# A change to a kernel

A Trainium2 kernel in Tile. Each change is traced through the code before it is run; then its result is given, and at the end why.

## The inputs

From the reference program:

~~~python
D_MODEL = 1024
BATCH = 1
SEQ = 512
DEPTH = 2
HEAD_DIM = 64
N_Q_HEADS = 8
N_KV_HEADS = 2
GQA_GROUP = N_Q_HEADS // N_KV_HEADS
ATTN_WIDTH = N_Q_HEADS * HEAD_DIM
KV_WIDTH = N_KV_HEADS * HEAD_DIM
N_CONV_GROUPS = 8
CONV_WIDTH = N_CONV_GROUPS * HEAD_DIM
MIX_WIDTH = ATTN_WIDTH + CONV_WIDTH
CONV_K = 3
WINDOW = 128
BLOCK = 128
D_FF = 2816
NORM_EPS = 1e-6
Q_END = ATTN_WIDTH
K_END = Q_END + KV_WIDTH
V_END = K_END + KV_WIDTH
CB_END = V_END + CONV_WIDTH
CC_END = CB_END + CONV_WIDTH
CH_END = CC_END + CONV_WIDTH
IN_WIDTH = CH_END
kernel_name = "hybrid_macaron_swa_shortconv"
_drawn_inputs = setup_inputs
def setup_inputs(seed: int = 0) -> dict:
    key = jax.random.key(seed)
    ks = jax.random.split(key, 20)
    f32 = jnp.float32
    def w(k, shape, fan_in):
        return jax.random.normal(k, shape, f32) * (fan_in ** -0.5)
    def gain(k, shape):
        return 1.0 + 0.05 * jax.random.normal(k, shape, f32)
    return {
        "x": jax.random.normal(ks[0], (BATCH, SEQ, D_MODEL), f32),
        "ffn1_norm": gain(ks[1], (DEPTH, D_MODEL)),
        "ffn1_wg": w(ks[2], (DEPTH, D_MODEL, D_FF), D_MODEL),
        "ffn1_wu": w(ks[3], (DEPTH, D_MODEL, D_FF), D_MODEL),
        "ffn1_wd": w(ks[4], (DEPTH, D_FF, D_MODEL), D_FF),
        "mix_norm": gain(ks[5], (DEPTH, D_MODEL)),
        "w_in": w(ks[6], (DEPTH, D_MODEL, IN_WIDTH), D_MODEL),
        "conv_w": w(ks[7], (DEPTH, CONV_K, CONV_WIDTH), CONV_K),
        "attn_sink": 0.5 * jax.random.normal(ks[8], (DEPTH, N_Q_HEADS), f32),
        "w_out": w(ks[9], (DEPTH, MIX_WIDTH, D_MODEL), MIX_WIDTH),
        "ffn2_norm": gain(ks[10], (DEPTH, D_MODEL)),
        "ffn2_wg": w(ks[11], (DEPTH, D_MODEL, D_FF), D_MODEL),
        "ffn2_wu": w(ks[12], (DEPTH, D_MODEL, D_FF), D_MODEL),
        "ffn2_wd": w(ks[13], (DEPTH, D_FF, D_MODEL), D_FF),
        "final_norm": gain(ks[14], (D_MODEL,)),
    }
def setup_inputs(seed=0):
    import zlib
    import numpy as np
    out = dict(_drawn_inputs(seed))
    spreads = {}
    factors = {'attn_sink': 5.274}
    for name, (base, spread) in spreads.items():
        noise = np.random.default_rng([zlib.crc32(name.encode()), seed]).standard_normal(out[name].shape)
        drawn = base * np.exp(spread * noise) if base else spread * noise
        out[name] = __import__('jax').numpy.asarray(drawn.astype(out[name].dtype))
    for name, factor in factors.items():
        out[name] = (out[name] * factor).astype(out[name].dtype)
    return out
~~~

## The kernel

This version passes the check below. Parts that the changes do not touch are left out, as marked.

~~~python
from contextlib import ExitStack, nullcontext
import concourse.bass as bass
import concourse.tile as tile
from concourse import mybir
from concourse.masks import make_identity
from concourse._compat import with_exitstack
F32 = mybir.dt.float32
F32R = mybir.dt.float32r
BF16 = mybir.dt.bfloat16
U16 = mybir.dt.uint16
I32 = mybir.dt.int32
AF = mybir.ActivationFunctionType
ALU = mybir.AluOpType
P = 128
D = 1024
S = 512
DEPTH = 2
HD = 64
NH = 8
NKV = 2
FF = 2816
KC = D // P
NT = S // P
EPS = 1e-6
FAR = -3.0e38
H = S // 2
INNER = (
    ("p", 0), ("d", (0,)), ("w", 1), ("w", 3), ("w", 5), ("w", 7), ("w", 9), ("s", 1), ("s", 5),
    ("d", (9, 10)),
)
LAST = INNER[:-2] + (("e", 5),)
FORMS = ("a11", "a12", "s2", "s3", "s1", "a22", "s4")
END_FORMS = ("a11", "s2", "s3", "s1", "a12", "a22", "s4")
END_LOADS = ("a11", "s1", "s3", "a12", "a22")
END = (
    ("x", "b11", (0, 0, 1)), ("x", "t2", (1, 0, -1)), ("y", "t3", (1, 1, 1)), ("x", "t1", (1, 1, -1)),
    ("w", "b21", (0, 0, 1)), ("y", "t4", (1, 0, 1)), ("x", "b22", (0, 1, 1)),
)
SHARES = ((0, 0, 1), (0, 0, 1), (1, 0, -1), (1, 1, 1), (1, 1, -1), (1, 0, 1), (0, 1, 1))
SENT_AT = {3: (0, 0), 4: (1, 1), 5: (1, 0)}
BACK_AT = {4: ((0, 0), (0, 1)), 5: ((1, 0),)}
FINAL_AT = {4: (), 5: (4, 5)}
STREAM_BACK_AT = {9: 0, 11: 1, 16: 2, 18: 3}
SCORES_AT = (5, 6, 7, 8, 9, 10, 12, 13)
SEND_AT = {7: 1, 9: 3, 11: 5}
TURN_AT = (6, 9, 8, 11, 10, 13, 14, 15)
VALUES_AT = (7, 10, 9, 12, 11, 14, 15, 16)
WARM = 3
XT_TAGS = ("sc", "aux", "aux", "mm", "sc", "sc", "aux", "aux")
OPEN = 3
SPLIT_AHEAD = 2
LOAD_AHEAD = 4
CHAINS = (
    ("x", "b11", True), ("w", "b21", True), ("x", "t2", False), ("y", "t3", True),
    ("x", "t1", False), ("y", "t4", False), ("x", "b22", False),
)
@with_exitstack
def trunk_kernel(
    ctx: ExitStack,
    tc: tile.TileContext,
    x: bass.AP,
    ffn1_norm: bass.AP,
    ffn1_wg: bass.AP,
    ffn1_wu: bass.AP,
    ffn1_wd: bass.AP,
    mix_norm: bass.AP,
    w_in: bass.AP,
    conv_w: bass.AP,
    attn_sink: bass.AP,
    w_out: bass.AP,
    ffn2_norm: bass.AP,
    ffn2_wg: bass.AP,
    ffn2_wu: bass.AP,
    ffn2_wd: bass.AP,
    final_norm: bass.AP,
    out: bass.AP,
):
    nc = tc.nc
    pe, act, dve = (mybir.EngineType.PE, mybir.EngineType.Activation, mybir.EngineType.DVE)
    const = ctx.enter_context(tc.tile_pool(name="const", bufs=1))
    xpool = ctx.enter_context(tc.tile_pool(name="xpool", bufs=1))
    wpool = ctx.enter_context(tc.tile_pool(name="wpool", bufs=1))
    work = ctx.enter_context(tc.tile_pool(name="work", bufs=1))
    ps = ctx.enter_context(tc.tile_pool(name="ps", bufs=1, space=bass.MemoryType.PSUM))
    def psum(tag, shape, name):
        return ps.tile(shape, F32, tag=tag, bufs={"mm": 4, "sc": 2, "aux": 2}[tag], name=name)
    def g2(name, dt=F32, shape=(P, S)):
        return work.tile(list(shape), dt, tag="g2", bufs=14, name=name)
    def g8(name, dt=F32R, shape=(P, 2, 2, S)):
        return work.tile(list(shape), dt, tag="g8", bufs=4, name=name)
    def parts_of(name):
        t = g8(name)
        return t[:, 0], t[:, 1]
    def stock(name, dt=F32, shape=(P, KC, P)):
        return wpool.tile(list(shape), dt, tag="raw", bufs=8, name=name)
    def form(name, dt=F32R, shape=(P, KC // 2, H)):
        return xpool.tile(list(shape), dt, tag="xf", bufs=14, name=name)
    def small(name, n=NT, dt=F32):
        return work.tile([P, n], dt, tag="small", bufs=16, name=name)
    def f32(ap):
        return ap.bitcast(F32)
    def words(ap):
        return ap.bitcast(U16).rearrange("p (n two) -> p two n", two=2)
    def lay_apart(src, name):
        halves = g2(f"halves_{name}", U16, (P, 2, S))
        nc.scalar.copy(halves, words(src))
        return halves
    zero = const.tile([P, S], BF16, name="zero")
    nc.vector.memset(zero, 0.0)
    idle = psum("sc", [P, S], "idle")
    def spin(n, into=idle):
        for _ in range(n):
            nc.tensor.matmul(into, zero[:, :P], zero, start=True, stop=True)
    spin(WARM)
    NROW = 16 + 2 * 16 + 24
    rows = [work.tile([n, P], F32, tag=f"rows{n}", bufs=1, name=f"rows{n}") for n in (16, NROW - 16)]
    sink = const.tile([P, DEPTH * NH], F32, name="sink")
    def load_rest():
        for i, w in enumerate((mix_norm, ffn2_norm)):
            nc.sync.dma_start(
                rows[1][16 * i : 16 * i + 16, :], w.rearrange("l (c p) -> (l c) p", p=P)
            )
        nc.sync.dma_start(rows[1][32:56, :], conv_w.rearrange("l k (c p) -> (l k c) p", p=P))
        nc.sync.dma_start(sink, attn_sink.rearrange("l h -> (l h)").partition_broadcast(P))
    ident = const.tile([P, P], F32, name="ident")
    make_identity(nc, ident)
    ones = const.tile([P, P], F32, name="ones")
    nc.gpsimd.memset(ones, 1.0)
    ones_r = const.tile([P, P], F32R, name="ones_r")
    nc.gpsimd.tensor_copy(ones_r, ones)
    par = const.tile([P, NROW], F32, name="par")
    def turn_rows(i):
        n = rows[i].shape[0]
        rp = psum("aux", [P, n], f"par_ps{i}")
        nc.tensor.transpose(rp, rows[i], ident[:n, :n])
        nc.scalar.copy(par[:, 16 * i : 16 * i + n], rp)
    def gain_of(i, c):
        at = 16 * (i % 3) + 8 * (i // 3) + c
        return par[:, at : at + 1]
    def conv_of(l, k, c):
        at = 48 + 12 * l + 4 * k + c
        return par[:, at : at + 1]
# ... lines 143 to 145 left out
    roomy = set()
    state = {"raw": 0, "split": 0, "group": 0, "late": None}
    def add_unit(*unit):
        units.append(unit)
        return len(units) - 1
    def rows_of(src, k0, kc, col, wide):
        return src[k0 * P : (k0 + kc) * P, col : col + wide].rearrange("(k p) n -> p k n", p=P)
    def load(r, n, a, b):
        src, k0, _, col, wide = units[n][0]
        nc.sync.dma_start(r[:, a:b, :], rows_of(src, k0 + a, b - a, col, wide))
    def need_raw(u):
        while state["raw"] <= min(u, len(units) - 1):
            n = state["raw"]
            _, _, kc, _, wide = units[n][0]
            name, shape = f"raw_{n}", (P, kc, wide)
            r = form(name, F32, shape) if n in roomy else stock(name, shape=shape)
            if n >= OPEN:
                load(r, n, 0, kc)
            for more in units[n][1:]:
                nc.gpsimd.dma_start(out=r, in_=rows_of(*more), accum_op=ALU.add)
            raw_of[n] = r
            state["raw"] += 1
    def split(hi, lo, raw, eng=nc.vector):
        return nc.scalar.copy(hi, raw), eng.tensor_sub(lo, raw, f32(hi))
    def split_far(hi, lo, raw):
        nc.scalar.activation(lo, raw, AF.Copy, scale=-1.0)
        nc.scalar.copy(hi, raw)
        return nc.gpsimd.dma_start(out=f32(lo), in_=raw, accum_op=ALU.add)
    def need_split(g):
        while state["split"] <= min(g, len(order) - 1):
# ... lines 176 to 204 left out
            hi = wpool.tile(shape, F32R, tag="wh", bufs=3, name=f"wh_{n}")
            lo = wpool.tile(shape, F32R, tag="wl", bufs=3, name=f"wl_{n}")
# ... lines 207 to 230 left out
    def take_split(ahead=SPLIT_AHEAD):
        n = state["group"]
        state["group"] += 1
        need_split(n + ahead)
        return n, *split_of.pop(n)
    def group(rhs, between=None, own=None, order=range(KC), tag="mm"):
        n, hi, lo = own or take_split()
        acc = psum(tag, [P, S], f"acc_{n}")
        order = order[: len(rhs)]
        first, last = order[0], order[-1]
        late = n == OPEN
# ... lines 242 to 252 left out
    def abreast(kc):
        return max(1, KC // kc) if kc in (2, 4) else 1
    def level(n, hi, lo, rhs, wide):
        accs = [psum("mm", [P, S], f"acc_{n}_{j}") for j in range(wide)]
        cols = [slice(j * P, (j + 1) * P) for j in range(wide)]
        for k, (xh, xl) in enumerate(rhs):
            for j in range(wide):
                nc.tensor.matmul(accs[j], hi[:, k, cols[j]], xh, start=k == 0, stop=False)
                nc.tensor.matmul(accs[j], lo[:, k, cols[j]], xh, start=False, stop=False)
            for j in range(wide):
                nc.tensor.matmul(
                    accs[j], hi[:, k, cols[j]], xl, start=False, stop=k + 1 == len(rhs)
                )
        return accs
    def halves_of(n, wide, last):
        blocks = list(range(0, n, wide))
        return blocks[len(blocks) // 2 :] + blocks[: len(blocks) // 2] if last else blocks
    def down(rhs, fresh=False, last=False):
        wide = abreast(len(rhs))
        for c in halves_of(KC, wide, last):
            n, hi, lo = take_split()
            if fresh and c == 0:
                yield from enumerate(level(n, hi, lo, rhs, wide))
                continue
            for j in range(wide):
                cols = slice(j * P, (j + 1) * P)
                own = (f"{n}_{j}", hi[:, :, cols], lo[:, :, cols])
                tag = ("sc", "sc", "aux", "aux")[j] if fresh else "mm"
                yield c + j, group(rhs, own=own, tag=tag)
    def plan():
        def cols(src, k0, kc, n, how=None, last=False):
            wide = abreast(kc)
            for b in halves_of(n, wide, last):
                order.append((add_unit((src, k0, kc, b * P, wide * P)), how))
        def plain(wg, wu, b):
            for w in (wg, wu):
                for j in range(2):
                    order.append((add_unit((w, 0, KC, (2 * b + j) * P, P)), None))
        def seven(at, how):
            u = len(units)
            for what in (((0, 0),), ((1, 0), (1, 1)), ((0, 1),), ((1, 0), (0, 0)), ((1, 1),)):
                for h in range(2):
                    add_unit(*(at(o, j, h) for o, j in what))
            order.extend((u, (what, h, how(what, h))) for what in FORMS for h in range(2))
# ... lines 297 to 336 left out
    MIX_COLS = (2, 0, 1, 5, 7, 3, 6, 8, 4)
    plan()
    xpair = [xpool.tile([P, 2, S], F32, tag=f"x{c}", name=f"x{c}") for c in range(KC // 2)]
    xs = [xpair[c // 2][:, c % 2, :] for c in range(KC)]
    eps = const.tile([P, 1], F32, name="eps")
    nc.gpsimd.memset(eps, EPS)
    def newton(out, guess, mean):
        nc.vector.tensor_mul(out, guess, guess)
        nc.vector.scalar_tensor_tensor(mean, mean, -0.5, out, op0=ALU.mult, op1=ALU.mult)
        nc.vector.scalar_tensor_tensor(out, mean, 1.5, guess, op0=ALU.add, op1=ALU.mult)
    class Norm:
        def __init__(self, i):
            self.i = i
            self.h = [None] * KC
            self.acc = None
            self.inv = None
            self.full = []
            self.seven = Seven(self.full, room_g8, f"{i}")
            self.make, self.forms = self.seven.make, self.seven.forms
            self.pairs = {}
            self.begun = set()
            self.order = range(KC)
        def take(self, c, src=None):
            xc = xs[c] if src is None else src
            g = gain_of(self.i, c)
            if c % 2 == 0:
                self.pair = [form(f"x{n}_{self.i}_{c}", shape=(P, 2, S)) for n in "hl"]
            hi, lo = (t[:, c % 2, :] for t in self.pair)
            self.h[c] = (hi, lo)
            nc.scalar.activation(hi, xc, AF.Copy, scale=g)
            nc.vector.scalar_tensor_tensor(lo, xc, g, f32(hi), op0=ALU.mult, op1=ALU.subtract)
        def square(self, c):
            if self.acc is None:
                self.acc = work.tile([P, S], F32, tag="nacc", bufs=1, name=f"nacc_{self.i}")
                nc.scalar.activation(self.acc, xs[c], AF.Square)
                return
            sq = work.tile([P, S], F32, tag="nsq", bufs=2, name=f"nsq_{self.i}_{c}")
            nc.scalar.activation(sq, xs[c], AF.Square)
            nc.vector.tensor_add(self.acc, self.acc, sq)
        def take_half(self, o, t):
# ... lines 377 to 390 left out
            if self.acc is None:
                self.acc = work.tile([P, S], F32, tag="nacc", bufs=1, name=f"nacc_{self.i}")
            acc = self.acc[:, at]
            for m in range(2 * o, 2 * o + 2):
                sq = work.tile([P, 2, H], F32, tag="nsq", bufs=2, name=f"nsq_{self.i}_{m}_{t}")
# ... lines 396 to 402 left out
        def parts(self):
            hi, lo = g2(f"sqh_{self.i}", F32R), g2(f"sql_{self.i}", F32R)
            split(hi, lo, self.acc)
            return hi, lo
        def groups(self, n, accs=()):
            accs = list(accs) or [group(self.h, order=self.order)]
            parts = None if self.inv else self.parts()
            while len(accs) < n:
                due = parts and len(accs) == 1
                accs.append(
                    group(self.h, lambda k, hi, lo: due and k == 2 and self.factors(parts))
                )
            return accs
        def factors(self, parts):
# ... lines 417 to 420 left out
            self.inv = work.tile([P, S], F32, tag="inv", bufs=2, name=f"inv_{i}")
# ... lines 422 to 427 left out
            newton(self.inv, r, v)
        def scale(self, halves=(0, 1)):
            for half in halves:
                self.full.append(g8(f"hf_{self.i}_{half}", F32, (P, KC // 2, S)))
                for c in range(4 * half, 4 * half + 4):
                    nc.vector.scalar_tensor_tensor(
                        self.full[half][:, c % 4, :],
                        xs[c],
                        gain_of(self.i, c),
                        self.inv,
                        op0=ALU.mult,
                        op1=ALU.mult,
                    )
    class Seven:
        def __init__(self, full, room, name, far=()):
            self.full, self.room, self.name, self.forms = full, room, name, {}
            self.far = far
# ... lines 445 to 487 left out
    def room_g8(name):
        t = g8(f"sums_{name}", F32, (P, 2, KC // 2, H))
        return t[:, 0], t[:, 1]
    def room_form(name):
        return [form(f"sum{n}_{name}", F32) for n in range(2)]
# ... lines 493 to 497 left out
    xin = [xin[n // 2][:, n % 2] for n in range(4)]
    def load_x(tp, c0, n, queue=nc.sync):
        half, j = divmod(c0, NT)
        queue.dma_start(
            xin[2 * half + tp][:, :, j * P : (j + n) * P],
            x[0, 2 * tp * P : 2 * (tp + 1) * P, c0 * P : (c0 + n) * P].rearrange(
                "(t p) d -> p t d", p=P
            ),
        )
# ... lines 507 to 526 left out
    tps = [None] * KC
    def turn_x(c):
        half, j = divmod(c, NT)
        tps[c] = psum(XT_TAGS[c], [P, S], f"xt_{c}")
        for t in range(NT):
            nc.tensor.transpose(
                tps[c][:, t * P : (t + 1) * P],
                xin[2 * half + t // 2][:, t % 2, j * P : (j + 1) * P],
                ident,
            )
    def copy_x(c, eng=nc.vector):
        (eng.copy if eng is nc.scalar else eng.tensor_copy)(xs[c], tps[c])
    def squares(n):
        for t in range(2):
            at = n // 2 * NT + n % 2 * 2 + t
            nc.scalar.activation(
                g2(f"xsq_{n}_{t}"), xin[n][:, t, :], AF.Square, accum_out=s8[:, at : at + 1]
            )
    first = [
        tuple(wpool.tile([P, KC, P], F32R, tag=f"w{p}", bufs=3, name=f"w{p}_{n}") for p in "hl")
# ... lines 547 to 549 left out
    def own(n, a, b):
        hi, lo = first[n]
        split(hi[:, a:b, :], lo[:, a:b, :], (r0, r1, r2)[n][:, a:b, :])
# ... lines 553 to 636 left out
    bias_f = const.tile([P, NH * P], F32, name="bias")
    bias = bias_f.bitcast(BF16).rearrange("p (h k) -> p h k", h=NH)
    def bias_steps():
        made = {}
        def masks():
            di = g2("dist_i", I32, (P, 2 * P))
            nc.gpsimd.iota(di, pattern=[[-1, 2 * P]], base=P, channel_multiplier=1)
            df = work.tile([P, 2 * P], F32, tag="nsq", bufs=2, name="dist")
            nc.vector.tensor_copy(df, di)
            m0 = work.tile([P, 2 * P], F32, tag="nsq", bufs=2, name="mask0")
            m1 = g2("mask1", F32, (P, 2 * P))
            nc.vector.tensor_scalar(m0, df, 0.0, FAR, op0=ALU.is_lt, op1=ALU.mult)
            nc.vector.tensor_scalar(m1, df, float(P), FAR, op0=ALU.is_ge, op1=ALU.mult)
            nc.vector.tensor_add(m0, m0, m1)
            made["m"] = df, m0
        def heads(*hs):
            df, m0 = made["m"]
            for h in hs:
                nc.vector.scalar_tensor_tensor(
                    bias[:, h, :], df, -(2.0 ** -(h + 1)), m0, op0=ALU.mult, op1=ALU.add
                )
        def step(n):
            with tc.issue_after(state["rest"]):
                if n == 0:
                    masks()
                else:
                    heads(*((0, 1), (2, 3), (4,), (5,), (6,), (7,))[n - 1])
# ... lines 664 to 677 left out
    def stream(accs, wh, wl, xh, xl, h, start):
        for u in range(2):
            tok = slice(u * P, (u + 1) * P)
            for k in range(2):
                for i, (x_, w) in enumerate(((xh, wh), (xl, wh), (xh, wl))):
# ... lines 683 to 689 left out
                    )
    def share(ops, by, between, y=None, soon=None, behind=(), still=None, on=None):
        accs = dict(on or {})
        for step, (acc, operand, start) in enumerate(CHAINS):
# ... lines 694 to 729 left out
    class Apart:
        def __init__(self, name):
            self.name, self.y = name, {}
            self.sent = {}
        def add(self, t, o, acc, by):
            if (t, o) not in self.y:
                self.y[t, o] = g2(f"apart{t}_{o}_{self.name}")
                nc.scalar.activation(self.y[t, o], acc, AF.Copy, scale=by)
                return
            part = self.y[t, o]
            nc.vector.scalar_tensor_tensor(part, acc, by, part, op0=ALU.mult, op1=ALU.add)
        def send(self, o, t):
            to = self.sent[o, t] = g8(f"turned_{self.name}_{o}_{t}", U16, (P, 2, NT, H))
            for u in range(2):
                halves = lay_apart(self.y[2 * t + u, o], f"{self.name}_{o}_{2 * t + u}")
                nc.sync.dma_start_transpose(
                    to.rearrange("p a c s -> p (a c) s")[:, :, u * P : (u + 1) * P],
                    halves.rearrange("p a n -> p (a n)"),
                )
        def back(self, o, t):
            for m in range(2 * o, 2 * o + 2):
                part = xpair[m][:, :, t * H : (t + 1) * H]
                if (o, t) in self.sent:
                    whole = g2(f"back_{self.name}_{m}_{t}")
                    j = 2 * (m - 2 * o)
                    with tc.issue_after(state["cast"]):
                        nc.scalar.copy(
                            words(whole).rearrange("p two (c s) -> p two c s", c=2),
                            self.sent[o, t][:, :, j : j + 2, :],
                        )
                    nc.vector.tensor_add(part, part, whole.rearrange("p (c s) -> p c s", c=2))
                    continue
                tp = psum("sc", [P, 2, H], f"back_{self.name}_{m}_{t}")
                for j in range(2):
                    c = (2 * m + j) % NT
                    for u in range(2):
                        nc.tensor.transpose(
                            tp[:, j, u * P : (u + 1) * P],
                            self.y[2 * t + u, o][:, c * P : (c + 1) * P],
                            ident,
                        )
                nc.vector.tensor_add(part, part, tp)
    def ahead(ops, at):
        return lambda step: ops.make(*at.get(step, ()))
    def ffn(norm, stages, after=None, late=None):
        acts = {}
        def plain(b):
            gates = []
            def gate(acc):
                t = g2(f"gate_{norm.i}_{b}_{len(gates)}")
                nc.vector.tensor_mul(t, acc, norm.inv)
                nc.scalar.activation(t, t, AF.Silu)
                nc.vector.tensor_mul(t, t, norm.inv)
                gates.append(t)
            hi, lo = parts_of(f"a_{norm.i}_{b}")
            def up(j, acc):
                t = gates[j]
                nc.vector.tensor_mul(t, acc, t)
                split(hi[:, j, :], lo[:, j, :], t)
# ... lines 789 to 805 left out
            acts[b] = (hi, lo)
        def winograd2(b, between=None):
            name = f"{norm.i}_{b}"
            accs = {}
# ... lines 810 to 812 left out
            def keep(what, u, src):
                kept[what, u] = g2(f"{what}_{name}_{u}")
                nc.scalar.copy(kept[what, u], src)
            for step, (acc, operand, start) in enumerate(CHAINS):
# ... lines 817 to 848 left out
                if step < 3:
                    norm.make(CHAINS[step + 4][1])
                if between:
                    between(step)
            if b in blocks:
                crossing.append(Crossing(b, name, ups, {0: (0, 1), 1: (2, 3)}))
            if b in blocks:
                return
            if b in tails:
                crossing.append(Tail(b, name, ups))
                return
            if b in few:
                raws[b] = [form(f"raw_a{n}_{name}", F32, (P, 2, S)) for n in range(2)]
            def turn(c, tag="sc"):
                tp = psum(tag, [P, S], f"at_{name}_{c}")
                for t in range(NT):
                    nc.tensor.transpose(
                        tp[:, t * P : (t + 1) * P], ups[t][:, c * P : (c + 1) * P], ident
                    )
                if b in few:
                    nc.scalar.copy(raws[b][c // 2][:, c % 2, :], tp)
                    return
                if b + c // 2 not in acts:
                    acts[b + c // 2] = [form(f"a{n}_{name}_{c}", shape=(P, 2, S)) for n in "hl"]
                hi, lo = acts[b + c // 2]
                split(hi[:, c % 2, :], lo[:, c % 2, :], tp)
            pending.extend(lambda *tag, c=c: turn(c, *tag) for c in range(NT))
        class Crossing:
            def __init__(self, b, name, ups, due):
                self.b, self.name, self.ups, self.due = b, name, ups, due
                self.steps = 0
                self.to = None
            def send(self, t):
                if self.to is None:
                    self.to = g8(f"turned_{self.name}", U16, (P, 2, NT, S))
                halves = lay_apart(self.ups[t], f"{self.name}_{t}")
                nc.sync.dma_start_transpose(
                    self.to.rearrange("p a c s -> p (a c) s")[:, :, t * P : (t + 1) * P],
                    halves.rearrange("p a n -> p (a n)"),
                )
            def step(self):
                n = self.steps
                self.steps += 1
                for t in self.due.get(n, ()):
                    self.send(t)
                at = n - 5
                if at in (0, 1) and self.b != max(blocks):
                    self.join(*((0, 1), (2, 3))[at])
                    return at == 1
                return False
            def join(self, *cs):
                if self.b not in raws:
                    raws[self.b] = g8(f"raw_a_{self.name}", F32, (P, KC // 2, S))
                with tc.issue_after(state["cast"]):
                    for c in cs:
                        nc.scalar.copy(words(raws[self.b][:, c, :]), self.to[:, :, c, :])
            def join_half(self, t):
                if self.b not in raws:
                    raws[self.b] = g8(f"raw_a_{self.name}", F32, (P, KC // 2, S))
                at = slice(t * H, (t + 1) * H)
                with tc.issue_after(state["cast"]):
                    for c in (0, 2):
                        whole = raws[self.b][:, c : c + 2, :].rearrange("p c s -> p (c s)")
                        nc.scalar.copy(
                            words(whole).rearrange("p two (c s) -> p two c s", c=2)[:, :, :, at],
                            self.to[:, :, c : c + 2, at],
                        )
        class Tail:
            def __init__(self, b, name, ups):
                self.b, self.name, self.ups = b, name, ups
            def step(self):
                return False
            def during(self, n):
                if n == 1:
                    self.to = [form(f"turned{h}_{self.name}", U16, (P, NT, S)) for h in range(2)]
                for t in {1: (0, 1), 2: (2, 3)}.get(n, ()):
                    halves = lay_apart(self.ups[t], f"{self.name}_{t}")
                    for h in range(2):
                        nc.sync.dma_start_transpose(
                            self.to[h][:, :, t * P : (t + 1) * P], halves[:, h, :]
                        )
                if n == 5:
                    self.whole = g8(f"raw_a_{self.name}", F32, (P, 2, 2, S))
                    self.rejoin(0)
            def rejoin(self, j):
                whole = self.whole[:, j].rearrange("p c s -> p (c s)")
                with tc.issue_after(state["cast"]):
                    for h in range(2):
                        nc.scalar.copy(
                            words(whole)[:, h, :],
                            self.to[h][:, 2 * j : 2 * (j + 1), :].rearrange("p c s -> p (c s)"),
                        )
            def parts(self, j):
                hi, lo = acts[self.b + j] = [form(f"a{n}_{self.name}_{j}", shape=(P, 2, S)) for n in "hl"]
                split(hi, lo, self.whole[:, j])
        def shared(b):
            return Seven(lambda: [raws[b], raws[b + 2]], room_form, f"s_{norm.i}_{b}")
        def joined(between):
            def step(n):
                if n == 3:
                    crossing[0].join_half(0)
                if n == 4:
                    crossing.pop(0).join_half(1)
                if crossing and isinstance(crossing[-1], Tail):
                    crossing[-1].during(n)
                between(n)
            return step
        def turns(step):
            if step < 2:
                flush()
            if step == 2:
                flush(2, "mm")
            crossing[:] = [c for c in crossing if not c.step()]
        crossing = []
        sevens = [b for what, b in stages if what == "s"]
        blocks = [b + j for what, b in stages if what in "se" for j in (0, 2)]
        few = [b + 4 for what, b in stages if what == "e"]
        tails = [b[0] for what, b in stages if what == "d" and len(b) == 2]
        raws = {}
        pending = []
        def flush(n=1, *tag):
            for _ in range(n):
                if pending:
                    pending.pop(0)(*tag)
        end = None
        kept = {}
        apart = Apart(f"{norm.i}")
        for i, (what, b) in enumerate(stages):
            if what == "w" and stages[i + 1][0] == "s":
                ops = shared(sevens[0])
                winograd2(b, ahead(ops, {3: ("b11",), 4: ("b21",), 5: ("t2",), 6: ("t3",)}))
            elif what == "w":
                if after is None and b == 1:
                    end = apart = Finale()
                between = late if b == 5 else end.step if end else None
                winograd2(b, between)
            if what == "s" and end:
                ends = [
                    Seven(full, None, f"e_{n}")
                    for n, full in enumerate((lambda b=b: [raws[b + 4], raws[b + 6]], raws[b + 8]))
                ]
                def between(step):
                    if 0 < step < 3:
                        flush(2, "mm")
                    for at, n, operand in ((3, 0, "b11"), (4, 1, "b11"), (5, 0, "t2"), (6, 1, "t2")):
                        if step == at:
                            ends[n].make(operand)
                share(ops, 0.5, joined(between), apart, still=kept)
            elif what == "e":
                end.last(ends, kept)
                return
            elif what == "s" and b == sevens[0]:
                then = shared(sevens[1])
                share(
                    ops,
                    0.5,
                    joined(ahead(then, {3: ("b11",), 4: ("b21",), 5: ("t2",), 6: ("t3",)})),
                    apart,
                    still=kept,
                )
            elif what == "s":
                def between(step):
                    if step == 1:
                        crossing[0].rejoin(1)
                    if step in (4, 5):
                        with tc.issue_after(state["rest"]):
                            crossing[0].parts(step - 4)
                    if step in SENT_AT:
                        apart.send(*SENT_AT[step])
                    if step == 6:
                        apart.back(1, 1)
                share(then, 0.5, between, apart, behind=(0, 2, 3), on=kept)
            if what == "p":
                plain(b)
                if late:
                    turn_rows(1)
            if what != "d":
                continue
            rhs = [(acts[k][0][:, j, :], acts[k][1][:, j, :]) for k in b if k in acts for j in range(2)]
            final = i + 1 == len(stages)
            if final:
                after.norm.order = halves_of(KC, 1, True)
            for c, acc in down(rhs, b == (0,), final):
                if b == (0,):
                    made = {0: "b21", 2: "t2", 5: "t3"}
                    if c in made:
                        norm.make(made[c])
                if b == (0,) and norm.i == 0:
                    part = g2(f"down_{c}")
                    nc.scalar.activation(part, acc, AF.Copy, scale=0.5)
                    nc.gpsimd.dma_start(out=xs[c], in_=part, accum_op=ALU.add)
                else:
                    nc.vector.scalar_tensor_tensor(
                        xs[c], acc, 0.5, xs[c], op0=ALU.mult, op1=ALU.add
                    )
                flush()
                if final:
                    for quarter in BACK_AT.get(c, ()):
                        apart.back(*quarter)
                    for k in FINAL_AT.get(c, (c,)):
                        after(k)
    class Finale:
        def __init__(self):
            self.y, self.steps = [], 0
            self.to = None
            self.gain = []
        def step(self, step):
            n = self.steps
            self.steps += 1
            if n < NT:
                self.send(n)
            tps = []
            for t, tag in {0: ((0, "sc"), (1, "sc")), 2: ((2, "aux"), (3, "aux"))}.get(n, ()):
                tp = psum(tag, [P, S], f"yt_{t}")
                for j in range(NT):
                    nc.tensor.transpose(
                        tp[:, j * P : (j + 1) * P], xs[j][:, t * P : (t + 1) * P], ident
                    )
                tps.append(tp)
            if n == 0:
                self.y.append([bias_f[:, half * S : (half + 1) * S] for half in range(2)])
                self.y.append([g2(f"ytok1_{half}") for half in range(2)])
                for t in range(2):
                    nc.scalar.copy(self.y[t][0], tps[t])
            if n == 2:
                self.late = tps
            if n == 3:
                for t in (2, 3):
                    room = xpool.tile([P, 2, S], F32, tag=f"x{t}", name=f"ytok{t}")
                    self.y.append([room[:, half, :] for half in range(2)])
                    nc.scalar.copy(self.y[t][0], self.late[t - 2])
            if n in STREAM_BACK_AT:
                t = STREAM_BACK_AT[n]
                with tc.issue_after(state["cast"]):
                    nc.scalar.copy(words(self.y[t][1]), self.to[:, :, t, :])
        def send(self, j):
            if j == 0:
                self.to = g8("turned_x", U16, (P, 2, NT, S))
            halves = lay_apart(xs[NT + j], f"x_{j}")
            nc.sync.dma_start_transpose(
                self.to.rearrange("p a t s -> p (a t) s")[:, :, j * P : (j + 1) * P],
                halves.rearrange("p a n -> p (a n)"),
            )
        def add(self, t, o, acc, by):
            part = self.y[t][o]
            nc.vector.scalar_tensor_tensor(part, acc, by, part, op0=ALU.mult, op1=ALU.add)
        def close(self, acc, t, half, by, ssq, c0=0):
            wide = acc.shape[1]
            y = self.y[t][half][:, c0 : c0 + wide]
            nc.vector.scalar_tensor_tensor(y, acc, by, y, op0=ALU.mult, op1=ALU.add)
            sq = work.tile([P, S], F32, tag="nsq", bufs=2, name=f"ysq_{half}_{t}_{c0}")
            nc.scalar.activation(sq[:, :wide], y, AF.Square, accum_out=ssq)
        def guess(self, t, ssq, rest):
            r = small(f"r_end{t}", 1)
            nc.scalar.activation(r, ssq, AF.Abs_reciprocal_sqrt, scale=1.0 / D, bias=rest)
            return r
        def mend(self, t, ssq, rest, r):
            v, y = (small(f"{n}_end{t}", 1) for n in "vy")
            nc.vector.scalar_tensor_tensor(v, ssq, 1.0 / D, rest, op0=ALU.mult, op1=ALU.add)
            newton(y, r, v)
            return y
        def root(self, t, ssq, rest):
            return self.mend(t, ssq, rest, self.guess(t, ssq, rest))
        def last(self, ops, accs):
            for half in range(2):
                gb = g2(f"gain_{half}")
                nc.sync.dma_start(
                    gb, final_norm[half * S : (half + 1) * S].partition_broadcast(P)
                )
                self.gain.append(gb)
            done = small("done", NT)
            def first(acc, t, half, by):
                rest = done[:, t : t + 1]
                self.close(acc, t, half, by, rest)
                y = self.y[t][half]
                nc.gpsimd.tensor_mul(y, y, self.gain[half])
                nc.vector.tensor_scalar(rest, rest, 1.0 / D, EPS, op0=ALU.mult, op1=ALU.add)
            def piece(acc, t, half, by, c0=0):
                ssq = small(f"ssq_end{t}_{c0}", 1)
                self.close(acc, t, half, by, ssq, c0)
                return ssq
            def scale(t, by, late):
                h = late if t < NT // 2 else 1 - late
                y = self.y[t][h]
                if late:
                    nc.vector.scalar_tensor_tensor(
                        y, y, by, self.gain[h], op0=ALU.mult, op1=ALU.mult
                    )
                else:
                    nc.scalar.activation(y, y, AF.Copy, scale=by)
                cols = slice(h * S, (h + 1) * S)
                queue = nc.scalar if not late and t == NT - 1 else nc.sync
                queue.dma_start(out[0, t * P : (t + 1) * P, cols], y)
            for step, (acc, operand, (o, half, sign)) in enumerate(END):
                by = 0.5 * sign
                for op in ops:
# ... lines 1145 to 1148 left out
                if start:
                    tag = {"x": "mm", "y": "sc", "w": "aux"}[acc]
                    accs[acc] = [psum(tag, [P, S], f"{acc}_e_{u}") for u in range(2)]
                for n, op in enumerate(ops):
                    xh, xl = op.forms[operand]
# ... lines 1154 to 1157 left out
                for u in range(2):
                    t = 2 * half + u
                    if step < 3:
                        self.add(t, o, accs[acc][u], by)
                    elif step < 5:
                        first(accs[acc][u], t, o, by)
                    if step == 3 and u == 1:
                        self.add(t, 0, accs[acc][u], 0.5)
                    if step == 5:
                        ssq = piece(accs[acc][u], t, o, by)
                        by_t = self.root(t, ssq, done[:, t : t + 1])
                        for late in (1, 0):
                            scale(t, by_t, late)
            weights = []
            for op in ops:
# ... lines 1173 to 1178 left out
            def products(into, u, c0, wide, start):
                tok, cols = slice(u * P, (u + 1) * P), slice(c0, c0 + wide)
                for i, (xh, xl, wh, wl) in enumerate(weights):
                    for j, (x_, w) in enumerate(((xh, wh), (xl, wh), (xh, wl))):
                        nc.tensor.matmul(
                            into,
                            x_[:, tok],
                            w[:, cols],
                            start=start and i + j == 0,
# ... lines 1188 to 1191 left out
            a, b = NT - 2, NT - 1
            with tc.manual_schedule(engines={act, dve}):
                ssq = piece(products(accs["x"][0], 0, 0, S, False), a, 0, 0.5)
                early = self.guess(a, ssq, done[:, a : a + 1])
                by = self.mend(a, ssq, done[:, a : a + 1], early)
                for late in (0, 1):
                    scale(a, by, late)
                one = piece(products(psum("mm", [P, H], "z_0"), 1, 0, H, True), b, 0, 0.5)
                rest = done[:, b : b + 1]
                nc.vector.scalar_tensor_tensor(
                    rest, one, 1.0 / D, rest, op0=ALU.mult, op1=ALU.add
                )
                two = piece(products(psum("mm", [P, H], "z_1"), 1, H, H, True), b, 0, 0.5, H)
                by = self.mend(b, two, rest, self.guess(b, two, rest))
                for late in (1, 0):
                    scale(b, by, late)
    def mix(l, norm, after):
        q = [None] * NH
        mixed = [g8(f"m_{l}_{j}", F32, (P, KC // 2, S)) for j in range(2)]
        ops = Seven(mixed, room_g8, f"m_{l}", far=("t1", "t4", "b22"))
        def scaled(acc, name, by=None):
            t = g2(name)
            if by is None:
                nc.vector.tensor_mul(t, acc, norm.inv)
            else:
                nc.vector.scalar_tensor_tensor(t, acc, by, norm.inv, op0=ALU.mult, op1=ALU.mult)
            return t
# ... lines 1219 to 1228 left out
        def take_values():
            vf = scaled(vacc, f"vf_{l}")
            vp = psum("aux", [P, NT, NKV, HD], f"vp_{l}")
            for t in range(NT):
                nc.tensor.transpose(
                    vp[:, t].rearrange("p g d -> p (g d)"), vf[:, t * P : (t + 1) * P], ident
                )
            vv = stock(f"vv_{l}", F32R, (P, NT * NKV, 2, HD))
            vsrc = vp.rearrange("p t g d -> p (t g) d")
            nc.scalar.copy(vv[:, :, 0, :], vsrc)
            nc.vector.tensor_sub(vv[:, :, 1, :], vsrc, f32(vv[:, :, 0, :]))
            return vv
        class Unit:
            def __init__(self, n, g):
                self.n, self.g = n, g
                self.name = f"{l}_{n}_{g}"
                self.lo = 0 if n else P
            def scores(self):
# ... lines 1247 to 1283 left out
                for h in range(4):
                    p = self.p[:, h, lo:]
                    nc.vector.tensor_scalar(p, p, sums[:, h : h + 1], None, op0=ALU.mult)
            def send(self):
                self.room = crossing[:, todo.index(self) // 2 % 2, :]
                halves = self.room.bitcast(U16).rearrange("p (two n) -> p two n", two=2)
                nc.scalar.copy(halves, words(self.p.rearrange("p h k -> p (h k)")))
                self.turned = self.p.rearrange("p h k -> p (h k)").bitcast(U16)
                nc.sync.dma_start_transpose(
                    self.turned.rearrange("p (c q) -> p c q", q=P),
                    halves.rearrange("p two n -> p (two n)"),
                )
            def join(self, kb):
                whole = self.room[:, kb * 4 * P : (kb + 1) * 4 * P]
                with tc.issue_after(state["cast"]):
                    nc.scalar.copy(
                        words(whole).rearrange("p two (h q) -> p two h q", h=4),
                        self.turned.rearrange("p (two h k q) -> p k two h q", two=2, h=4, q=P)[:, kb],
                    )
                return whole.rearrange("p (h q) -> p h q", h=4)
# ... lines 1304 to 1338 left out
        def attend(step):
            done = None
            if step in SEND_AT:
                todo[SEND_AT[step]].send()
            for at, stage in ((VALUES_AT, "values"), (TURN_AT, "turn"), (SCORES_AT, "scores")):
                if step in at:
                    done = getattr(todo[at.index(step)], stage)() or done
            return done
# ... lines 1347 to 1361 left out
        step = 6
        def product():
            return group(norm.h, own=take_split(SPLIT_AHEAD - 1))
        def go_on():
            nonlocal step
            last = attend(step)
            if step == TURN_AT[-1]:
                state["turned"] = last.ins
            step += 1
            with tc.issue_after(last.ins) if last else nullcontext():
                need_split(state["group"] - 1 + SPLIT_AHEAD + (step >= TURN_AT[-1]))
# ... lines 1373 to 1403 left out
        share(ops, 1.0, after.step, soon={(0, 1): ("t2",), (1, 0): ("t1",), (1, 1): ("t3",), (2, 0): ("t4",)})
        state["late"] = None
    class into:
        def __init__(self, norm):
            self.norm = norm
        def __call__(self, c):
            self.norm.take(c)
            self.norm.square(c)
        def step(self, step):
            part = {3: (0, 0), 4: (1, 1), 5: (1, 0), 6: (0, 1)}.get(step)
            if part:
                self.norm.take_half(*part)
# ... lines 1416 to 1424 left out
_INS = [
# ... lines 1426 to 1428 left out
_OUTS = [((1, 512, 1024), "float32")]
def kernel(**inputs):
# ... lines 1431 to 1437 left out
    for name in _INS:
        a = _np.ascontiguousarray(inputs[name])
        arrays[f"in_{name}_dram"] = a
        args.append(nc.dram_tensor(f"in_{name}_dram", a.shape, _mybir.dt.from_np(a.dtype), kind="ExternalInput").ap())
    for i, (shape, dtype) in enumerate(_OUTS):
        dt = _mybir.dt.from_np(_np.dtype(dtype))
        args.append(nc.dram_tensor(f"out_{i}_dram", shape, dt, kind="ExternalOutput").ap())
# ... lines 1445 to 1449 left out
~~~

## The check

Each version is built for the chip and then run in the instruction-level simulator with its race detector on. The run must end, and the outputs must be finite and agree with the reference within bounds. A version can fail by a data race, a semaphore race, a deadlock, NaN or inf, wrong values, a read of memory that it has not written, or a refusal by the build. The simulator fills memory that was never written with NaN and refuses most reads of bytes that still belong to an earlier tile. Tile gives a tile its slot at its first write; tiles of one tag take their slots in the order in which the code first writes them, while other ready work may be reordered; a deadlock over slots is found when the kernel is built. The race detector takes semaphore waits and drains, with what follows from them, as order. Queue order serves between TensorE's matmuls and transposes, except in the row-tile case below; on another engine it does not order a compute instruction's write after an earlier compute instruction's read, whatever the distance. It also counts as data races, when nothing orders them, two engines on one PSUM bank and 32-partition quadrant, reads included; two matmuls from different row tiles of one tiling mode into one bank and quadrant; and two Pool instructions in which different Q7 cores both read or both write the same 16 partitions, the cores being counted from each operand's start partition. A wait on an engine's compute instruction covers its earlier compute instructions. Most reads of SBUF or PSUM bytes last written under another tensor's name are refused, padding included.

## Change 1, to the kernel above

~~~diff
--- before.py
+++ after.py
@@ -40,7 +40,10 @@
 SENT_AT = {3: (0, 0), 4: (1, 1), 5: (1, 0)}
 BACK_AT = {4: ((0, 0), (0, 1)), 5: ((1, 0),)}
 FINAL_AT = {4: (), 5: (4, 5)}
-STREAM_BACK_AT = {9: 0, 11: 1, 16: 2, 18: 3}
+STREAM_SENT_AT = {0: (4, 5), 1: (6, 7), 3: (0, 1), 4: (2, 3)}
+STREAM_BACK_AT = {
+    9: (0, 1), 10: (1, 1), 11: (2, 1), 16: (3, 1), 17: (0, 0), 18: (1, 0), 23: (2, 0), 24: (3, 0),
+}
 SCORES_AT = (5, 6, 7, 8, 9, 10, 12, 13)
 SEND_AT = {7: 1, 9: 3, 11: 5}
 TURN_AT = (6, 9, 8, 11, 10, 13, 14, 15)
@@ -1049,46 +1052,37 @@
                         after(k)
     class Finale:
         def __init__(self):
-            self.y, self.steps = [], 0
-            self.to = None
+            self.y, self.steps = [None] * NT, 0
+            self.to = [None] * 2
             self.gain = []
         def step(self, step):
             n = self.steps
             self.steps += 1
-            if n < NT:
-                self.send(n)
-            tps = []
-            for t, tag in {0: ((0, "sc"), (1, "sc")), 2: ((2, "aux"), (3, "aux"))}.get(n, ()):
-                tp = psum(tag, [P, S], f"yt_{t}")
-                for j in range(NT):
-                    nc.tensor.transpose(
-                        tp[:, j * P : (j + 1) * P], xs[j][:, t * P : (t + 1) * P], ident
-                    )
-                tps.append(tp)
-            if n == 0:
-                self.y.append([bias_f[:, half * S : (half + 1) * S] for half in range(2)])
-                self.y.append([g2(f"ytok1_{half}") for half in range(2)])
-                for t in range(2):
-                    nc.scalar.copy(self.y[t][0], tps[t])
-            if n == 2:
-                self.late = tps
-            if n == 3:
-                for t in (2, 3):
-                    room = xpool.tile([P, 2, S], F32, tag=f"x{t}", name=f"ytok{t}")
-                    self.y.append([room[:, half, :] for half in range(2)])
-                    nc.scalar.copy(self.y[t][0], self.late[t - 2])
+            for c in STREAM_SENT_AT.get(n, ()):
+                self.send(c)
             if n in STREAM_BACK_AT:
-                t = STREAM_BACK_AT[n]
-                with tc.issue_after(state["cast"]):
-                    nc.scalar.copy(words(self.y[t][1]), self.to[:, :, t, :])
-        def send(self, j):
+                self.back(*STREAM_BACK_AT[n])
+        def send(self, c):
+            half, j = divmod(c, NT)
             if j == 0:
-                self.to = g8("turned_x", U16, (P, 2, NT, S))
-            halves = lay_apart(xs[NT + j], f"x_{j}")
+                self.to[half] = g8(f"turned_x_{half}", U16, (P, 2, NT, S))
+            halves = lay_apart(xs[c], f"x_{c}")
             nc.sync.dma_start_transpose(
-                self.to.rearrange("p a t s -> p (a t) s")[:, :, j * P : (j + 1) * P],
+                self.to[half].rearrange("p a t s -> p (a t) s")[:, :, j * P : (j + 1) * P],
                 halves.rearrange("p a n -> p (a n)"),
             )
+        def back(self, t, half):
+            if self.y[t] is None:
+                if t == 0:
+                    rooms = [bias_f[:, h * S : (h + 1) * S] for h in range(2)]
+                elif t == 1:
+                    rooms = [g2(f"ytok{t}_{h}") for h in range(2)]
+                else:
+                    room = xpool.tile([P, 2, S], F32, tag=f"x{t}", name=f"ytok{t}")
+                    rooms = [room[:, h, :] for h in range(2)]
+                self.y[t] = rooms
+            with tc.issue_after(state["cast"]):
+                nc.scalar.copy(words(self.y[t][half]), self.to[half][:, :, t, :])
         def add(self, t, o, acc, by):
             part = self.y[t][o]
             nc.vector.scalar_tensor_tensor(part, acc, by, part, op0=ALU.mult, op1=ALU.add)
~~~

### Trace

1. Hunks in order.
 - Constants: `STREAM_SENT_AT` is new. `STREAM_BACK_AT` grows from four entries to eight (t, half) pairs keyed 9, 10, 11, 16, 17, 18, 23, 24.
 - `Finale.__init__`: `self.y` becomes `[None] * NT` and `self.to` becomes two entries.
 - `Finale.step`: the PE transposes of chunks 0 to 3 (PSUM tags "sc" and "aux") and their ACT copies go. All eight chunks are sent by DMA transpose.
 - `send`: two g8 tiles, `turned_x_0` and `turned_x_1`, each [P, 2, 4, 512] in U16. Halves use tag g2.
 - `back`: chooses a room on first use (`bias_f`, two g2 tiles, or xpool tags x2 and x3), then makes an ACT copy into `words(self.y[t][half])`.

2. The sends.
 - `{0: (4, 5), 1: (6, 7), 3: (0, 1), 4: (2, 3)}` gives `divmod(4, 4) = (1, 0)`, so `turned_x_1` is made at c=4. c=0 gives (0, 0), so `turned_x_0` is made at n=3.
 - Each j writes columns j*128 to (j+1)*128 of all 8 (a t) rows. Four chunks fill 512 columns, so each tile is fully written after its fourth send.
 - The source is 2 x 512 U16 per partition. The DMA is issued from `nc.sync`, has an SBUF destination, 2-byte elements and a partition count that is a multiple of 16 (128), which the Trainium skill (DMA) requires of a hardware transpose. Every transpose here stays on that queue, so no second transposing stream appears. Legal.

3. The layout of the copy. Row a*4+t, column j*128+p holds the half-word a of token t*128+partition, feature j*128+p of that half. `self.to[half][:, :, t, :]` is [P, 2, 512], and `words` of a [P, 512] F32 room is also [P, 2, 512]. Shapes agree, and token tile t lands in y[t]. The values are right for whichever pairs are copied.

4. Room lifetime.
 - Is x2 or x3 overwritten before its chunks are sent? Tag x2 held xs[4], xs[5], sent at n=0; x3 held xs[6], xs[7], sent at n=1. Their rooms are first written at n=11 and n=16, later in program order, so the sends read first.
 - Tags x0 and x1 are not reused, so sends at n=3 and 4 read live data.
 - `bias_f` gets both halves at n=9 half 1 and n=17 half 0. Its bf16 reads belong to the attention, which is finished by the last FFN.

5. How far does n run? `Finale` is made when `after is None and b == 1`, and the printed stage list that reaches `end.last` is `LAST`: p 0, d (0,), w 1, w 3, w 5, w 7, w 9, s 1, e 5.
 - w 1: `end.step` is passed. `winograd2` runs `for step, ... in enumerate(CHAINS)` with 7 entries and `between(step)` in that loop, giving n = 0..6.
 - w 3: n = 7..13.
 - w 5: `between = late if b == 5 else end.step if end else None`. Python takes this as `late if b == 5 else (...)`, so b=5 gets `late`, not `end.step`.
 - w 7: n = 14..20.
 - w 9: the next stage is "s", so the first branch runs with `ahead(ops, ...)`, not `end.step`.
 - s 1: `joined(between)` wraps a local function that never calls `end.step`. e 5 calls `end.last`.
 Total 21 calls, n = 0..20.

6. Could the old table resolve this otherwise? Old keys 9, 11, 16, 18 are all at most 20, so the passing version fits 21 calls. Could `late` be `end.step`? `end` is a local made inside `ffn`, while `late` is an argument, and `if late: turn_rows(1)` ties it to the FFN that loads the parameter rows. The final call is left out. Parts of `winograd2` are left out too, but the printed loop makes one call per chain.

7. Effect on the copies made.
 - n=9: (0,1); n=10: (1,1); n=11: (2,1); n=16: (3,1); n=17: (0,0); n=18: (1,0).
 - n=23 (2,0) and n=24 (3,0) never occur.
 - The keys 9, 16, 23 are each 7 apart, which matches a count in which w 5 also calls `step`. The dispatch line denies that.

8. Who then writes `y[2][0]` and `y[3][0]`? The rooms come from `back(2, 1)` and `back(3, 1)`, which write only `room[:, 1, :]`. The removed block held the old writer, `nc.scalar.copy(self.y[t][0], self.late[t - 2])`. No other printed line fills half 0 before it is read.
 - Readers: `add` uses `part` as both input and output. In `last`, at END step 3 (o=1, half=1), u=1 runs `self.add(t, 0, accs[acc][u], 0.5)` with t=3, reading `y[3][0]`. `piece(..., a, 0, 0.5)` with a=2 goes through `close` and reads `y[2][0]`.
 - `share` receives `apart = Finale()` and may read them earlier; its body is partly left out.
 - Those bytes were last written as x2 and x3 under the `xpair` names. The new tile `ytok2` or `ytok3` owns the slot but never wrote half 0. That is a refused read, not a small numeric error.

9. g8 slots, 4 in all.
 - From w 3 on, `turned_x_1` and `turned_x_0` hold two, where one was held before. Crossing b=1 takes `turned` and then `raws[1]`, making four. `turned` for 1 is freed by its join, and `raws[1]` lives until its share.
 - During w 5, crossing b=3 takes `turned`, again four, then `raws[3]` wants a fifth.
 - Does that close a cycle? `turned_x_1` is released by `back(3, 1)` at n=16, in w 7 step 2. That copy needs the x3 room and a NoSync edge to `state["cast"]`, neither naming `raws[3]`. w 7's products read the norm's forms, not `raws[3]`. It is later in the code on ACT, yet ready work may be reordered ahead.
 - `turned` for 5 queues behind `raws[3]` in the tag. Its g2 halves (4) and ups (4) plus `ytok1` (2) make 10 of 14 slots, though the g2 traffic of the left-out lines is not visible.
 - No cycle is shown by printed lines, but the margin is thin. A build deadlock is possible, not certain.

10. Remaining places. The removed PSUM use only frees "sc" and "aux" slots. The ACT copies run SBUF to SBUF with 2-byte outputs, which is legal since the PSUM write rule does not apply. `g2("ytok1_*")` shapes are unchanged.

11. Weighing. The two copies keyed 23 and 24 lie beyond the last call n=20, on every schedule, and the half-0 rooms of token tiles 2 and 3 are read by printed lines of `last`. The g8 pressure could stop the build earlier, but the printed lines show a way out. The forecast is a refused read of bytes that still belong to the earlier x tiles.

Verdict before the run: it reads memory that it has not written, or goes out of bounds (chance of passing: 7 in 100).

### Result

The version read memory that it had not written, or went out of bounds.

~~~text
RuntimeError: Attempt to read data for sbuf tensor ytok2_12417 (id: 2110) accessed memory that's potentially conflicting with
  - x2_91 (line 342, id: 16)
~~~

## Trying a fix

Steps 5, 7 and 8 found this fault: the message's `ytok2_12417` (id 2110) is the room in which copy (2, 0) never ran, and `x2_91` (id 16) is its slot's earlier owner. A repair in the table alone must place all eight copies within calls 0 to 20, respecting g8 slots.

~~~diff
--- before.py
+++ after.py
@@ -43,5 +43,5 @@
 STREAM_SENT_AT = {0: (4, 5), 1: (6, 7), 3: (0, 1), 4: (2, 3)}
 STREAM_BACK_AT = {
-    9: (0, 1), 10: (1, 1), 11: (2, 1), 16: (3, 1), 17: (0, 0), 18: (1, 0), 23: (2, 0), 24: (3, 0),
+    9: (0, 1), 10: (1, 1), 11: (2, 1), 12: (3, 1), 15: (0, 0), 16: (1, 0), 17: (2, 0), 18: (3, 0),
 }
 SCORES_AT = (5, 6, 7, 8, 9, 10, 12, 13)
~~~

All eight keys are now reached, so both halves of every room are written before `share` or `last` reads them. `turned_x_1` ends at n=12, before `raws[3]` is wanted in w 5; `turned_x_0` ends at n=18, the old table's last key, before `raws[5]` at w 7 step 5. The g8 count stays at four. The remaining risks are left-out g2 traffic and a later fault that the refused read hid; both look small. Chance of passing: 86 in 100.

The patched version passed the check.

The run confirms that eight reached copies suffice in the simulator; the patched version was not run on a chip. It cures the fault and adds no order. It gives up the late spacing: five copies come earlier, (3, 1), (0, 0) and (1, 0) among them, whose old keys were reached; no run tested those moves alone. "The g8 count stays at four" rests partly on left-out lines. No other printed place needs mending.

## Why change 1 failed

The deciding rule is that most reads of bytes still belonging to an earlier tile are refused, this one included. It comes from the check and the message; the call count comes from the code. Before the change, `nc.scalar.copy(self.y[t][0], self.late[t - 2])` at n=3 filled half 0 of both xpool rooms, and the keys of the half 1 copies ended at 18, inside the calls. A chip (not run) would add into stale feature-major stream data and give wrong output.

The trace in hindsight. The forecast was right. Step 5 decided it by counting 21 calls, and step 8 named the missing writer. The result settles the doubt of step 9 for the failing version: it built without a g8 deadlock, since the run reached a read. The patched version keeps the same two g8 tiles, releases `turned_x_1` earlier, and passes. Step 6 took it that `late` is not `end.step` in the final call, which is left out; the refused read agrees, since a step in w 5 as well would have reached both late keys. The message does not print the reading instruction; it may be an `add` on `y[2][0]` in `share`, which step 8 left open, or the `close` on `y[2][0]` in `last`, which step 8 named.

To carry over. When a change puts work under other keys of a step table, count how often the stepping function is really called, through each branch of the dispatch line, and check that every part of a reused room that is read later has a writer that really runs before the read.
